# A change to a kernel

A Trainium2 kernel in raw Bass for eight cores. Each change is traced through the code before it is run; then its result is given, and at the end why.

## The inputs

From the reference program:

~~~python
D_MODEL = 1024
BATCH = 2
SEQ = 8192
DEPTH = 2
DEC_BATCH = 16
DEC_SEQ = 2048
PAST_LEN = 128
POOL_WIDTH = D_MODEL
N_POOL_GROUPS = 4
POOL_GROUP = POOL_WIDTH // N_POOL_GROUPS
POOL_WINDOWS = (2, 4, 8, 16)
CONV_WIDTH = D_MODEL
CONV_K = 3
IN_COLS = POOL_WIDTH + 3 * CONV_WIDTH + 2 * D_MODEL
FFN_HIDDEN = ((8 * D_MODEL // 3 + 255) // 256) * 256
EPS = 1e-6
kernel_name = "hybrid_pool_shortconv_encoder"
def setup_inputs(seed: int = 0) -> dict:
    key = jax.random.key(seed)
    ks = jax.random.split(key, 16)
    f32 = jnp.float32
    x_prompt = jax.random.normal(ks[0], (BATCH, SEQ, D_MODEL), f32)
    x_sample = jax.random.normal(ks[1], (DEC_BATCH, DEC_SEQ, D_MODEL), f32)
    w_in = jax.random.normal(ks[2], (DEPTH, D_MODEL, IN_COLS), f32) * D_MODEL ** -0.5
    pool_w = jax.random.normal(ks[3], (DEPTH, N_POOL_GROUPS, POOL_GROUP, POOL_GROUP), f32) * POOL_GROUP ** -0.5
    pool_scale = 1.0 + 0.1 * jax.random.normal(ks[4], (DEPTH, POOL_WIDTH), f32)
    conv_w = jax.random.normal(ks[5], (DEPTH, CONV_K, CONV_WIDTH), f32) * CONV_K ** -0.5
    w_out = jax.random.normal(ks[6], (DEPTH, D_MODEL, D_MODEL), f32) * D_MODEL ** -0.5
    w_ffn_gate = jax.random.normal(ks[7], (DEPTH, D_MODEL, FFN_HIDDEN), f32) * D_MODEL ** -0.5
    w_ffn_up = jax.random.normal(ks[8], (DEPTH, D_MODEL, FFN_HIDDEN), f32) * D_MODEL ** -0.5
    w_ffn_down = jax.random.normal(ks[9], (DEPTH, FFN_HIDDEN, D_MODEL), f32) * FFN_HIDDEN ** -0.5
    g_pre_mix = 1.0 + 0.05 * jax.random.normal(ks[10], (DEPTH, D_MODEL), f32)
    g_post_mix = 1.0 + 0.05 * jax.random.normal(ks[11], (DEPTH, D_MODEL), f32)
    g_pre_ffn = 1.0 + 0.05 * jax.random.normal(ks[12], (DEPTH, D_MODEL), f32)
    g_post_ffn = 1.0 + 0.05 * jax.random.normal(ks[13], (DEPTH, D_MODEL), f32)
    return {"x_prompt": x_prompt, "x_sample": x_sample, "w_in": w_in, "pool_w": pool_w,
            "pool_scale": pool_scale, "conv_w": conv_w, "w_out": w_out, "w_ffn_gate": w_ffn_gate,
            "w_ffn_up": w_ffn_up, "w_ffn_down": w_ffn_down, "g_pre_mix": g_pre_mix,
            "g_post_mix": g_post_mix, "g_pre_ffn": g_pre_ffn, "g_post_ffn": g_post_ffn}
~~~

## The kernel

This version passes the check below. Parts that the changes do not touch are left out, as marked.

~~~python
import contextlib
import numpy as np
import concourse.bass as bass
import concourse.mybir as mybir
from concourse.bass_utils import run_bass_kernel_spmd
F32 = mybir.dt.float32
BF16 = mybir.dt.bfloat16
AF = mybir.ActivationFunctionType
ALU = mybir.AluOpType
NCORES = 8
D = 1024
KC = 8
FF = 2816
JC = 22
DEPTH = 2
PAD = 8
HALO = 16
SEG = 2048
UW = SEG + 2 * HALO
BLK = 516
BLK_HALF = BLK // 2
JH = JC // 2
JW = JH * 128
WX = BLK + 2 * PAD
WIN = (2, 4, 8, 16)
EPS = 1e-6
# ... lines 27 to 38 stand in the diff
QUARTER = {1: 1, 2: 2, 4: 3}
NSUM = 4
# ... lines 41 to 47 stand in the diff
FULL = {"vc": KC, "gb": KC, "od": KC, "gu": JC, "dc": 2 * KC}
AC_OF = {"wo": 0, "pp": 0, "x2": 1, "dn": 2}
RS_OF = {"wo": 0, "dn": 0, "pp": 1, "nd": 1, "x2": 1}
# ... lines 51 to 62 left out
PH = _phases()
NPH = len(PH)
def halves(w):
    return 1 if w <= 512 else 2
class Order:
    def __init__(self, plan):
        self.steps = []
        self.num = {}
# ... lines 71 to 81 left out
        self.copied = {}
# ... lines 83 to 85 left out
        self.bank = {}
        self.before = {}
# ... lines 88 to 100 left out
        self.credit = None
# ... lines 102 to 115 left out
    def load(self, kind, l, i, use, off=0, nel=None, keep=True):
# ... lines 117 to 134 left out
        kind, l, i, off0, nel, keep = self.plan[u]
# ... lines 136 to 159 left out
        self.units.append(dict(kind=kind, l=l, i=i, cast=cast, pos=pos, parts=parts, at=at, store=store,
                               former=sorted(set(former)), source=self.copied.get(key)))
# ... lines 162 to 179 left out
        self.bank[me] = b
        self.before[me] = [self.tenant[b + h] for h in range(n)]
# ... lines 182 to 193 left out
    def defer(self, nmm, steps, tag):
        self.waiting.append([nmm, list(steps), tag])
# ... lines 196 to 202 left out
    def drain(self, tag):
        while any(it[2] == tag for it in self.waiting):
            self.run_step()
    def tick(self, nmm, parts=1):
# ... lines 207 to 215 left out
        while self.waiting and self.waiting[0][0] <= 0 and self.credit >= 1:
            self.run_step()
            self.credit -= 1
        self.credit = min(self.credit, 1)
# ... lines 220 to 234 left out
    def square(self, name, p, k):
        if k > 0:
            self.take_sq(name, p, k)
        else:
            self.ac_before[name, p] = self.ac_user[AC_OF[name]]
            self.ac_user[AC_OF[name]] = (name, p)
        self.counted("sq_" + name, p, k)
    def norm(self, name, p, w):
# ... lines 243 to 256 left out
    def prep_squares(self, p):
        return [lambda: self.put("edge", p)] + [(lambda k=k: self.square("pp", p, k)) for k in range(KC)]
    def prep_steps(self, p):
        w = PH[p][5] + 2 * PAD
        return ([None] * 3 + [lambda: self.norm("pp", p, w)] + [None] * 2
                + [(lambda k=k: self.counted("hm", p, k)) for k in range(KC)])
# ... lines 263 to 274 left out
    def convert(self, *after):
        if self.todo and self.converting:
# ... lines 277 to 280 left out
            if k == "dc":
                for m in QUARTER.values():
                    self.copied["dc", 1, 4 * i + m] = ("cv", q % NCV, n)
            else:
                self.copied[k, 1, i] = ("cv", q % NCV, n)
# ... lines 286 to 298 stand in the diff
                if part == 2:
                    for m in SUM_AT.values():
                        self.copied["dd", l, NSUM * c + m] = ("wq", 0, 16 * (q + 1))
# ... lines 302 to 322 left out
    def gates(self, p, c, un, fresh=True, hook=None):
# ... lines 324 to 337 left out
        if not hook:
            self.group("b", p, c, n=n)
# ... lines 340 to 346 stand in the diff
        for c in range(KC + 1):
            if c < KC:
# ... lines 349 to 351 left out
    def chain_mix(self, p):
        def first():
            self.norm("wo", p, PH[p][5])
        def step(k):
# ... lines 356 to 358 left out
            if k >= 2:
                if p == 0:
                    self.counted("sq_x0", p, k - 2)
                else:
                    self.square("x2", p, k - 2)
        def second():
            self.norm("x2", p, PH[p][5])
        def store():
            if p < NPH - 1:
                self.put("x_store", p)
        def done():
            if p + 2 < NPH:
# ... lines 371 to 377 stand in the diff
        def first():
            self.norm("dn", p, PH[p][5])
        def step(k):
            self.counted("of_mul", p, k)
            if p == NPH - 1:
# ... lines 383 to 386 left out
    def w_out(self, p):
        l, w = PH[p][0], PH[p][5]
        for c in range(KC):
            un = self.load("od", l, c, ("od", p, c))
            self.group("wo", p, c, n=halves(w))
            self.release(un, "wo", p, c)
# ... lines 393 to 402 stand in the diff
        norm = []
        self.drain(("m", p))
        for i, j in enumerate(j for q in range(JH) for j in (q, q + JH)):
            un = self.load("gu", l, j, ("gu", p, j), keep=p > 3 or j % 3 == p - 1)
            self.group("g", p, j, n=halves(w))
            self.group("up", p, j, n=halves(w))
# ... lines 409 to 428 stand in the diff
                for h in range(2):
                    i = 4 * (c % 4) + ((1, 2), (0, 3))[c // 4][h]
                    us.append(self.load("dc", 0, i, ("dc", p, c, h), keep=p > 3 or i % 3 == p - 1))
                self.group("dc", p, c, n=halves(w), mm=JC)
                for un in us:
                    self.release(un, "dc", p, c)
                self.counted("of_copy", p, c)
                self.square("dn", p, c)
                self.weight_sums(p, JC + c)
# ... lines 438 to 474 left out
    def first_two(self):
# ... lines 476 to 507 left out
        self.w_out(0)
        for v in range(len(tail) + 1):
            if v < len(tail):
                front(*tail[v])
            if v > 0:
                gates(*tail[v - 1])
# ... lines 514 to 524 stand in the diff
            self.mixer(p)
            if p + 1 < NPH:
                self.defer(0, self.prep_squares(p + 1), ("s", p + 1))
                self.defer(0, self.prep_steps(p + 1), ("p", p + 1))
            self.gate_up(p - 1, True)
# ... lines 530 to 532 left out
        self.gate_up(NPH - 1)
# ... lines 534 to 540 left out
    def wait_ge(self, sem, value):
        if self.had.get(sem.name, 0) < value:
            self.had[sem.name] = value
            self.e.wait_ge(sem, value)
# ... lines 545 to 554 left out
def build_nc():
# ... lines 556 to 565 left out
    yout = nc.dram_tensor("yout", [3, 128, KC, SEG], F32, kind="ExternalOutput").ap()
    x1 = nc.dram_tensor("x1", [3, 128, KC, UW], F32, kind="Internal").ap()
    wcs = nc.dram_tensor("wcs", [DEPTH, 4, 128, 2048], BF16, kind="Internal").ap()
    full = {"vc": wvc, "gb": wgb, "od": wod, "gu": wgu, "dc": wqd.rearrange("l c q p n -> l (c q) p n"), "pt": wpt, "pw": pwd}
    half = {k: nc.dram_tensor("h" + k, [DEPTH, n, 128, UNIT[k]], BF16, kind="Internal").ap()
            for k, n in FULL.items()}
    half["dd"] = nc.dram_tensor("hdd", [DEPTH, 4 * NSUM, 128, JW], BF16, kind="Internal").ap()
    first_pass = Order(None)
    order = Order(first_pass.asked)
    steps, num, units = order.steps, order.num, order.units
    with contextlib.ExitStack() as es:
        def sb(name, shape, dt):
            return es.enter_context(nc.sbuf_tensor(name, shape, dt))
        x_ts = [sb(f"x_t{i}", [128, KC, WX], F32) for i in range(2)]
# ... lines 580 to 587 stand in the diff
        sgt = [sb(f"sg{i}", [128, BLK], F32) for i in range(NSG)]
        sqt = [sb(f"sq{i}", [128, WX], BF16) for i in range(NSQ)]
        acs = [sb(f"ac{i}", [128, WX], F32) for i in range(3)]
        sms = [sb(f"sm{i}", [128, WX], BF16) for i in range(3)]
        rss = [sb(f"rs{i}", [128, WX], F32) for i in range(2)]
# ... lines 593 to 595 left out
        onef = sb("onef", [128, 1], F32)
        epst = sb("epst", [128, 1], F32)
        cs = sb("cs", [128, NCONST], F32)
# ... lines 599 to 609 stand in the diff
            return hid[:, first:second + 1:second - first, 0:w]
        def sem(name):
            return es.enter_context(nc.semaphore(name))
        made = {k: sem("made_" + k) for k in ("v", "c", "u", "ga", "gb", "b", "pt", "wo", "g", "up", "dc", "dn", "nm",
# ... lines 614 to 619 left out
        glu_step, om_scaled, hf_made, of_scaled = (
            sem("glu_step"), sem("om_scaled"), sem("hf_made"), sem("of_scaled"))
        first_summed, halves_summed, part_summed = sem("first_summed"), sem("halves_summed"), sem("part_summed")
        hm_made, edges_done, squared_v, x_added_v, x_last_v = (
            sem("hm_made"), sem("edges_done"), sem("squared_v"), sem("x_added_v"), sem("x_last_v"))
        gated, sum_added, x_added, x_last_p = sem("gated"), sem("sum_added"), sem("x_added"), sem("x_last_p")
# ... lines 626 to 631 left out
        y_added = [sem(f"y_added{i}") for i in range(4)]
# ... lines 633 to 636 left out
        wc_stored = [sem(f"wc_stored{i}") for i in range(2)]
# ... lines 638 to 712 left out
        def of_whole(p, k):
            if p < PS:
                return [(out_step, out_steps["of_copy", p, k])]
# ... lines 716 to 721 stand in the diff
            if user[0] == "v":
                return of_whole(user[1], user[2] + 4)[0]
            if user[0] == "g":
                return glu_step, 2 * num["glu", *user[1:]]
            return mix_step, 3 * num["mix", *user[1:]]
        def sq_freed(user):
            if user[0] == "nd":
                return made["nd"], num[user]
# ... lines 730 to 745 left out
        def x_updated(p, k):
            if (p, k) in x_add_v:
                return x_added_v, x_add_v[p, k]
            return x_added, x_add_p[p, k]
# ... lines 750 to 758 left out
        def cc(i):
            return cs[:, i:i + 1]
# ... lines 761 to 764 left out
        def bank(*tenant, w):
            n = len(order.before[tenant])
            return pv(order.bank[tenant], n, w // n)
        def sv(ap, n):
            return ap if n == 1 else ap.rearrange("p (t n) -> p t n", t=n)
# ... lines 770 to 783 left out
        def tensor_program(e):
# ... lines 785 to 791 left out
            for s in steps:
                kind = s[0]
                if kind in ("v", "c", "u", "ga", "gb", "b"):
# ... lines 795 to 822 left out
                    if h == n - 1:
                        mm.then_inc(made[kind], 1)
                elif kind == "pt":
# ... lines 826 to 836 left out
                    mm.then_inc(made["pt"], 1)
                elif kind == "wo":
# ... lines 839 to 849 left out
                    if h == n - 1:
                        mm.then_inc(made["wo"], 1)
                elif kind in ("g", "up"):
# ... lines 853 to 865 left out
                    if h == n - 1:
                        mm.then_inc(made[kind], 1)
                elif kind == "dc":
                    p, c, h = s[1:]
                    ow = PH[p][5]
                    n = halves(ow)
                    w = ow // n
                    us = [order.unit_of["dc", p, c, i] for i in range(2)]
                    bank_ready(("dc", p, c), h)
                    weights_ready(us[0])
                    weights_ready(us[1])
                    pe.wait_ge(glu_step, 2 * num["glu", p, JC - 3])
                    for j in range(JC):
                        if j == JC - 2:
                            pe.wait_ge(glu_step, 2 * num["glu", p, JC - 1])
                        mm = e.matmul(pv(order.bank["dc", p, c] + h, 1, w), lhsT=wt(us[j // JH], j % JH * 128),
                                      rhs=hid_c[:, j, h * w:h * w + w], start=(j == 0), stop=(j == JC - 1))
                    if h == n - 1:
                        mm.then_inc(made["dc"], 1)
                elif kind == "dn":
                    p, c, m = s[1:]
                    w = PH[p][5] // 2
                    u = order.unit_of["dn", p, c, m]
                    if m in ON:
                        pe.wait_ge(*part_done(p, c, ON[m]))
                    else:
                        bank_ready(("dn", p, c, m), 0)
                    weights_ready(u)
                    if m == 1:
                        pe.wait_ge(glu_step, 2 * num["glu", p, JH - 1])
                    elif m == 5:
                        pe.wait_ge(first_summed, num["hs1", p, JH - 1])
                    elif m in (2, 3):
                        pe.wait_ge(glu_step, 2 * num["glu", p, JC - 1])
                    else:
                        pe.wait_ge(halves_summed, 2 * num["hs2", p, JH - 1])
# ... lines 902 to 905 left out
                    mm.then_inc(made["dn"], 1)
                elif kind == "nm":
# ... lines 908 to 911 left out
                    if name == "x2" and p == 0:
# ... lines 913 to 916 left out
                        mm.then_inc(made["nm"], 1)
                    else:
# ... lines 919 to 924 left out
                        if h == n - 1:
                            mm.then_inc(made["nm"], 1)
                elif kind == "nd":
# ... lines 928 to 938 left out
                    mm.then_inc(made["nd"], 1)
        def scalar_program(e):
            act = Engine(e)
            def square(name, p, k, src, w, n, s):
                if k == 0:
                    if order.ac_before[name, p] is not None:
                        act.wait_ge(*ac_freed(order.ac_before[name, p]))
                    dst = acct[name]
                else:
                    if order.sq_before[name, p, k] is not None:
                        act.wait_ge(*sq_freed(order.sq_before[name, p, k]))
                    dst = sqt[order.sq[name, p, k]]
                e.activation(out=sv(dst[:, 0:w], n), in_=src, func=AF.Square).then_inc(squared, 1)
            for s in steps:
                kind = s[0]
                if kind == "cv_copy":
# ... lines 955 to 957 left out
                    act.wait_ge(made["v"], num["v", p, c])
# ... lines 959 to 964 left out
                elif kind == "up_copy":
# ... lines 966 to 968 left out
                    act.wait_ge(made["u"], num["u", p, c])
# ... lines 970 to 977 left out
                elif kind == "conv":
# ... lines 979 to 985 left out
                    e.activation(out=T(T_YB[(f - 1) % 2], o0, o1), in_=T(T_CV[(f - 1) % 2], o0, o1), func=AF.Copy,
                                 scale=cc(PH[p][0] * 64 + 48 + c)).then_inc(yb_begun, 1)
                elif kind == "sig":
                    user = s[1:]
                    what, p, c = user
# ... lines 991 to 994 left out
                    act.wait_ge(made[what], num[what, p, c])
# ... lines 996 to 1004 left out
                elif kind == "pt_copy":
                    l, g, kp = s[1:]
                    b = order.bank["pt", l, g, kp]
                    act.wait_ge(made["pt"], num["pt", l, g, kp])
                    if l == 1:
                        act.wait_ge(made["wo"], num["wo", g + 2, KC - 1])
                        if g > 1:
                            act.wait_ge(copies["wc"][g % 2], order.copied["cs", 1, g - 2][2])
                    dst = staged(l, g).rearrange("p h (k c) -> p h k c", k=KC)[:, :, 2 * kp:2 * kp + 2, :]
                    e.activation(out=dst, in_=pv(b, 1, 512).rearrange("p (k h c) -> p h k c", k=2, h=2),
                                 func=AF.Copy).then_inc(pt_copied, 1)
                elif kind == "part_a":
                    p, c, m = s[1:]
                    w = PH[p][5] // 2
                    act.wait_ge(made["dn"], num["dn", p, c, m])
                    if m == 1:
                        if order.sg_before["t", p, c] is not None:
# ... lines 1022 to 1029 stand in the diff
                    q, p = s[1:]
                    l, c, part = order.chunks[q]
                    lo, hi = QCUT[part]
                    at = (1, 0) if p == 0 else (min(p + 1, NPH - 1), KC - 1)
# ... lines 1034 to 1042 left out
                    act.wait_ge(q_summed, 6 * (q + 1))
                    e.dma_start(out=half["dd"][l, NSUM * c:NSUM * c + NSUM, :, lo:hi].rearrange("s p n -> p s n"),
                                in_=quarter_sums(hi - lo)).then_inc(q_stored, 16)
# ... lines 1046 to 1063 stand in the diff
                    k = i // 2 + (4 if i % 2 == 0 else 0)
# ... lines 1065 to 1071 stand in the diff
                    square(name, p, c, bank("wo" if name == "wo" else "dc", p, c, w=ow), ow, halves(ow), s)
                elif kind == "sq_pp":
                    p, k = s[1:]
# ... lines 1075 to 1078 left out
                    square("pp", p, k, x_ts[p % 2][:, k, 0:hw], hw, 1, s)
                elif kind == "sq_x2":
                    p, k = s[1:]
                    ow = PH[p][5]
                    act.wait_ge(*x_updated(p, k))
                    square("x2", p, k, x_ts[p % 2][:, k, PAD:PAD + ow], ow, 1, s)
                elif kind == "sq_x0":
                    p, k = s[1:]
                    ow = PH[p][5]
                    act.wait_ge(*x_updated(p, k))
# ... lines 1089 to 1099 left out
                elif kind == "rstd":
# ... lines 1101 to 1103 left out
                    dst = rst[name][:, 0:w]
                    if name == "nd":
                        act.wait_ge(made["nd"], num["nd", p])
                        src = bank("nd", p, w=w)
                    else:
                        act.wait_ge(made["nm"], num["nm", name, p])
# ... lines 1110 to 1116 left out
                    e.activation(out=dst, in_=dst, func=AF.Exp, scale=-0.5).then_inc(rstd_step, 1)
                elif kind == "x_load":
# ... lines 1119 to 1129 left out
                    else:
                        for q in range(NPH // 2):
                            if PH[q][1] == u:
                                act.wait_ge(x_out[q % 2], 16 * (q // 2 + 1))
                                for i in range(4):
                                    act.wait_ge(y_added[i], 16 * (q + 1))
# ... lines 1136 to 1140 left out
                elif kind == "x_store":
                    p = s[1]
                    l, u, first, last, a, ow = PH[p]
                    for k in range(KC):
                        act.wait_ge(*x_updated(p, k))
                    dst = x1[u][:, :, a + HALO:a + HALO + ow] if l == 0 else yout[u][:, :, a:a + ow]
                    e.dma_start(out=dst, in_=x_ts[p % 2][:, :, PAD:PAD + ow]).then_inc(x_out[p % 2], 16)
                elif kind == "x_last":
                    p, k = s[1:]
                    if k % 2 == 0:
                        l, u, first, last, a, ow = PH[p]
                        act.wait_ge(x_last_p, k // 2 + 1)
                        e.dma_start(out=yout[u][:, k, a:a + ow],
                                    in_=x_ts[p % 2][:, k, PAD:PAD + ow]).then_inc(y_out[k], 16)
        def vector_program(e):
# ... lines 1156 to 1158 left out
            for s in steps:
# ... lines 1160 to 1171 left out
                elif kind == "cv_mul":
# ... lines 1173 to 1175 left out
                    dve.wait_ge(made["c"], num["c", p, c])
# ... lines 1177 to 1179 left out
                elif kind == "conv":
# ... lines 1181 to 1188 left out
                    e.scalar_tensor_tensor(out=T(yb, o0, o1), in0=T(cv, o0 - 1, o1 - 1), scalar=cc(cb + 40 + c),
                                           in1=T(yb, o0, o1), op0=ALU.mult, op1=ALU.add).then_inc(conv_step, 1)
                    dve.wait_ge(conv_step, 2 * f - 1)
                    e.scalar_tensor_tensor(out=T(yb, o0, o1), in0=T(cv, o0 + 1, o1 + 1), scalar=cc(cb + 56 + c),
                                           in1=T(yb, o0, o1), op0=ALU.mult, op1=ALU.add).then_inc(conv_step, 1)
                elif kind == "window":
# ... lines 1195 to 1204 left out
                    for i, (lo, hi, d0, d1) in enumerate(window_levels(o0, o1, g)):
# ... lines 1206 to 1208 left out
                        e.tensor_tensor(out=T(nx, lo, hi), in0=T(cur, lo - d0, hi - d0), in1=T(cur, lo + d1, hi + d1),
                                        op=ALU.add).then_inc(window_step, 1)
# ... lines 1211 to 1213 left out
                    for side in window_edges(p):
                        at = o0 - a if side == 0 else o1 - (a + ow - SEG) - 8
                        dve.wait_ge(window_step, n_windows)
                        e.tensor_tensor(out=T(cur, at, at + 8), in0=T(cur, at, at + 8),
                                        in1=cs[:, cor + 8 * side:cor + 8 * side + 8], op=ALU.mult).then_inc(window_step, 1)
                        n_windows += 1
                    dve.wait_ge(window_step, n_windows)
                    e.scalar_tensor_tensor(out=T(up, o0, o1), in0=T(up, o0, o1), scalar=float(-WIN[g]),
                                           in1=T(cur, o0, o1), op0=ALU.mult, op1=ALU.add).then_inc(window_step, 1)
                    n_windows += 1
                elif kind == "mix":
# ... lines 1225 to 1230 left out
                    dve.wait_ge(made["b"], num["b", p, c])
# ... lines 1232 to 1239 left out
                    if p > 1:
                        dve.wait_ge(made["wo"], num["wo", p - 1, KC - 1])
                        for g in range(max(0, p - 3)) if p < 8 else ():
                            dve.wait_ge(wc_stored[g % 2], order.copied["cs", 1, g][2])
                    e.tensor_tensor(out=m_of(p)[:, c, 0:ow], in0=ga[:, 0:ow], in1=gb[:, 0:ow],
                                    op=ALU.add).then_inc(mix_step, 1)
                elif kind == "glu":
                    p, j = s[1:]
                    ow = PH[p][5]
                    n = halves(ow)
                    tmp = sv(sgt[order.sg["g", p, j]][:, 0:ow], n)
                    dve.wait_ge(sig_step, 3 * num["sig", "g", p, j])
                    e.tensor_tensor(out=tmp, in0=bank("g", p, j, w=ow), in1=tmp, op=ALU.mult).then_inc(glu_step, 1)
                    dve.wait_ge(made["up"], num["up", p, j])
                    dve.wait_ge(glu_step, 2 * num[s] - 1)
# ... lines 1255 to 1260 stand in the diff
                        dve.wait_ge(made["dn"], num["dn", p - 1, 3, 3])
                    if p < PS:
                        e.tensor_tensor(out=sv(hid_c[:, j, 0:ow], n), in0=bank("up", p, j, w=ow), in1=tmp,
                                        op=ALU.mult).then_inc(glu_step, 1)
                    else:
                        w = ow // 2
                        q = j % JH
                        if j < JH:
                            if p > PS or q > 0:
                                dve.wait_ge(halves_summed, 2 * num["hs2", *((p, q - 1) if q else (p - 1, JH - 1))])
                            dst = hpair(hslot(1, q), NSLOT - 1, w)
                        else:
                            dst = hpair(hslot(2, q), hslot(3, q), w)
                        src = bank("up", p, j, w=ow)
                        e.tensor_tensor(out=dst, in0=src if n == 2 else sv(src, 2), in1=sv(tmp if n == 1 else
                                        sgt[order.sg["g", p, j]][:, 0:ow], 2), op=ALU.mult).then_inc(glu_step, 1)
                elif kind == "hs1":
                    p, q = s[1:]
                    w = PH[p][5] // 2
                    dve.wait_ge(glu_step, 2 * num["glu", p, q])
                    e.tensor_tensor(out=hid[:, hslot(5, q), 0:w], in0=hid[:, NSLOT - 1, 0:w],
                                    in1=hid[:, hslot(1, q), 0:w], op=ALU.subtract).then_inc(first_summed, 1)
                elif kind == "hs2":
                    p, q = s[1:]
                    w = PH[p][5] // 2
                    dve.wait_ge(glu_step, 2 * num["glu", p, q + JH])
# ... lines 1287 to 1293 left out
                elif kind == "part_v":
# ... lines 1295 to 1299 left out
                    dve.wait_ge(made["dn"], num["dn", p, c, m])
                    if m == 6:
                        dve.wait_ge(*part_done(p, c, 1))
                        dst, other = u, p1
                    elif m == 7:
                        dve.wait_ge(*part_done(p, c, 1))
                        if order.sg_before["v", p, c] is not None:
                            dve.wait_ge(*sg_freed(order.sg_before["v", p, c]))
# ... lines 1308 to 1320 stand in the diff
                    if k % 2 and p == 0:
                        hw = PH[p][5] + 2 * PAD
                        src = x_ts[p][:, k, 0:hw]
# ... lines 1324 to 1328 left out
                elif kind == "edge":
                    p = s[1]
                    l, u, first, last, a, ow = PH[p]
                    if l == 1:
                        xt, hw = x_ts[p % 2], ow + 2 * PAD
                        for side in window_edges(p):
# ... lines 1335 to 1339 left out
                            else:
                                dve.wait_ge(consts_in, 16)
                                e.tensor_scalar_mul(out=xt[:, :, lo:lo + PAD], in0=xt[:, :, lo:lo + PAD],
                                                    scalar1=cc(CB_MASK + side)).then_inc(edges_done, 1)
                            n_edges += 1
                elif kind == "hm":
# ... lines 1346 to 1354 left out
                    e.scalar_tensor_tensor(out=hm_of(p)[:, k, 0:hw], in0=x_ts[p % 2][:, k, 0:hw],
                                           scalar=cc(PH[p][0] * 64 + k), in1=rst["pp"][:, 0:hw], op0=ALU.mult,
                                           op1=ALU.mult).then_inc(hm_made, 1)
                elif kind == "om_mul":
                    p, k = s[1:]
# ... lines 1360 to 1366 stand in the diff
                    if (p, k) in x_add_v:
# ... lines 1368 to 1374 stand in the diff
                    dve.wait_ge(rstd_step, 2 * num["rstd", "x2", p])
                    dve.wait_ge(*x_updated(p, k))
                    if p > 0:
                        dve.wait_ge(made["up"], num["up", p - 1, JC - 1])
                    e.scalar_tensor_tensor(out=hf_t[:, k, 0:ow], in0=x_ts[p % 2][:, k, PAD:PAD + ow],
                                           scalar=cc(PH[p][0] * 64 + 16 + k), in1=rst["x2"][:, 0:ow], op0=ALU.mult,
                                           op1=ALU.mult).then_inc(hf_made, 1)
                elif kind == "of_mul":
                    p, k = s[1:]
                    ow = PH[p][5]
# ... lines 1385 to 1391 stand in the diff
                    if k % 2:
                        ow = PH[p][5]
# ... lines 1394 to 1400 stand in the diff
                kind = s[0]
                if kind == "gate_y":
# ... lines 1403 to 1410 left out
                elif kind in ("sq_wo", "sq_x2", "sq_dn", "sq_pp"):
# ... lines 1412 to 1415 left out
                    dst = sumt[name] if k == KC - 1 else acct[name]
# ... lines 1417 to 1419 left out
                    if k == KC - 1 and order.ac_before[name, p] is not None:
                        pool.wait_ge(made["nm"], num["nm", *order.ac_before[name, p]])
                    e.tensor_tensor(out=dst[:, 0:w], in0=acct[name][:, 0:w], in1=sqt[order.sq[name, p, k]][:, 0:w],
                                    op=ALU.add).then_inc(sum_added, 1)
                elif kind == "x_add":
                    p, k = s[1:]
                    if (p, k) in x_add_p:
# ... lines 1427 to 1433 stand in the diff
                        ow = PH[p][5]
# ... lines 1435 to 1441 stand in the diff
                    pool.wait_ge(of_scaled, num["of_mul", p, 2 * i + 1])
                    pool.wait_ge(x_out[p % 2], 16 * (p // 2 + 1))
                    if l == 0:
# ... lines 1445 to 1451 stand in the diff
                    lo, hi = QCUT[order.chunks[q][2]]
                    a21, a11, a12, a22 = (T(i, 0, hi - lo) for i in range(4))
# ... lines 1454 to 1458 left out
                    e.tensor_tensor(out=out[:, 0, :], in0=a21, in1=a22, op=ALU.add).then_inc(q_summed, 1)
                    pool.wait_ge(q_summed, 6 * q + 2)
                    e.tensor_tensor(out=a22, in0=a21, in1=a22, op=ALU.add).then_inc(q_summed, 1)
# ... lines 1462 to 1466 left out
                elif kind == "convert":
# ... lines 1468 to 1471 left out
                    else:
                        pool.wait_ge(made["up"], num[after])
                    if q >= NCV:
                        pool.wait_ge(w_converted[q % NCV], 16 * (q // NCV))
                    if k == "dc":
                        dst, src = half[k][1, 4 * i + 1:4 * i + 4], full[k][1, 4 * i + 1:4 * i + 4]
                    else:
                        dst, src = half[k][1, i], full[k][1, i]
                    e.dma_start(out=dst, in_=src).then_inc(w_converted[q % NCV], 16)
                elif kind == "load" and units[s[1]]["cast"]:
                    u = s[1]
                    un = units[u]
                    for v in un["former"]:
                        pool.wait_ge(made[order.freed[v][0]], num[order.freed[v]])
# ... lines 1486 to 1492 left out
        def sync_program(e):
            sp = Engine(e)
            for s in steps:
                kind = s[0]
                if kind == "start":
                    e.dma_start(out=cs[:], in_=cst[:]).then_inc(consts_in, 16)
# ... lines 1499 to 1504 left out
                elif kind == "load" and not units[s[1]]["cast"]:
                    u = s[1]
                    un = units[u]
                    for v in un["former"]:
                        sp.wait_ge(made[order.freed[v][0]], num[order.freed[v]])
# ... lines 1510 to 1524 left out
                elif kind == "wc":
                    l, g = s[1:]
                    sp.wait_ge(pt_copied, num["pt_copy", l, g, 3])
                    e.dma_start(out=wcs[l, g].rearrange("p (h n) -> p h n", h=2),
                                in_=staged(l, g)).then_inc(wc_stored[g % 2], 16)
                elif kind == "x_last":
                    p, k = s[1:]
                    if k % 2:
                        l, u, first, last, a, ow = PH[p]
                        sp.wait_ge(x_last_v, k // 2 + 1)
                        e.dma_start(out=yout[u][:, k, a:a + ow],
                                    in_=x_ts[p % 2][:, k, PAD:PAD + ow]).then_inc(y_out[k], 16)
            for i in range(2):
                sp.wait_ge(x_out[i], 16 * ((NPH - i) // 2))
            for i in range(4):
                sp.wait_ge(y_added[i], 16 * (NPH - 1))
# ... lines 1541 to 1604 left out
    for kind in range(2):
# ... lines 1606 to 1629 left out
    for core in range(NCORES):
# ... lines 1631 to 1651 left out
    for core in range(NCORES):
# ... lines 1653 to 1661 left out
~~~

## The check

Each version is built for the chip and then run in the instruction-level simulator with its race detector on. The run must end, and the outputs must be finite and agree with the reference within bounds. A version can fail by a data race, a semaphore race, a deadlock, NaN or inf, wrong values, a read of memory that it has not written, or a refusal by the build. The simulator fills memory that was never written with NaN and refuses most reads of bytes that still belong to an earlier tile. The race detector takes semaphore waits and drains, with what follows from them, as order. Queue order serves between TensorE's matmuls and transposes, except in the row-tile case below; on another engine it does not order a compute instruction's write after an earlier compute instruction's read, whatever the distance. It also counts as data races, when nothing orders them, two engines on one PSUM bank and 32-partition quadrant, reads included; two matmuls from different row tiles of one tiling mode into one bank and quadrant; and two Pool instructions in which different Q7 cores both read or both write the same 16 partitions, the cores being counted from each operand's start partition. A wait on an engine's compute instruction covers its earlier compute instructions. Most reads of SBUF or PSUM bytes last written under another tensor's name are refused, padding included.

## Change 1, to the kernel above

~~~diff
--- before.py
+++ after.py
@@ -27,12 +27,12 @@
 CB_MASK = 128
 CB_CORR = 130
 NCONST = CB_CORR + 2 * 4 * 16
-RING = 17152
+RING = 25344
 NW = 20
 NCV = 8
 NSG = 5
 NSQ = 3
-PS = 5
+PS = 6
 SEQ = ((0, 1), (0, 5), (0, 2), (0, 6), (0, 4), (1, 1), (0, 7), (1, 6), (1, 5), (0, 3), (1, 2), (1, 7), (1, 4), (2, 1),
        (2, 6), (2, 5), (1, 3), (2, 2), (2, 7), (2, 4), (3, 1), (3, 6), (3, 5), (2, 3), (3, 7), (3, 2), (3, 4), (3, 3))
 ON = {2: 1, 7: 6, 3: 5}
@@ -41,7 +41,7 @@
 AMID = 6
 SUM_AT = {5: 0, 6: 1, 7: 2, 3: 3}
 QCUT = ((0, 512), (512, 1024), (1024, JW))
-QPER = (1, 2, 3, 3, 3) + 6 * (2,)
+QPER = 12 * (2,)
 HGRP = {1: 0, 2: 1, 3: 2, 5: 3, 6: 4, 7: 5, 4: 6}
 NSLOT = 7 * JH + 1
 UNIT = {"vc": 2048, "gb": 3072, "cs": 1024, "od": 1024, "gu": 2048, "dd": JW, "dc": JW, "pt": 2048, "pw": 512}
@@ -286,13 +286,13 @@
     def weight_sums(self, p, i):
         per = QPER[p] if p < len(QPER) else 0
         for n in range(per):
-            if i == 9 * n + 1:
+            if i == 13 * n + 1:
                 self.chunk_of[p, n] = self.n_chunk
                 self.put("q_load", self.n_chunk, p)
                 self.n_chunk += 1
-            if i == 9 * n + 9:
+            if i == 13 * n + 9:
                 self.counted("q_sum", self.chunk_of[p, n])
-            if i == 9 * n + 11:
+            if i == 13 * n + 12:
                 q = self.chunk_of[p, n]
                 self.put("q_store", q)
                 l, c, part = self.chunks[q]
@@ -340,7 +340,7 @@
         if fresh:
             self.release(un, "b", p, c)
         self.counted("mix", p, c)
-        if c % 2 == 0:
+        if 0 < c < 7:
             self.convert("mix", p, c)
     def mixer(self, p):
         l = PH[p][0]
@@ -371,7 +371,7 @@
                 self.put("x_load", p + 2)
         adds = [(lambda k=k: step(k)) for k in range(KC + 2)]
         norm = ([second, None, None] + [(lambda k=k: self.counted("hf", p, k)) for k in range(KC)] + [None] * 4 + [done])
-        if p < 2:
+        if p == 0:
             return [first, None, None] + adds + [store, None, None], norm
         return [first, None, None] + [f for a in adds for f in (a, None)] + [store], norm
     def chain_ffn(self, p):
@@ -393,10 +393,10 @@
             self.counted("om_copy", p, c)
             self.square("wo", p, c)
         adds, norm = self.chain_mix(p)
-        if p < 2:
-            self.defer(40 if p else 8, adds + norm, ("m", p))
+        if p == 0:
+            self.defer(8, adds + norm, ("m", p))
         else:
-            self.defer(40, adds, ("m", p))
+            self.defer(40, adds, ("a", p))
             return norm
     def gate_up(self, p, amid=False):
         l, w = PH[p][0], PH[p][5]
@@ -409,20 +409,23 @@
             self.release(un, "up", p, j)
             self.take_sg("g", p, j)
             self.counted("sig", "g", p, j)
-            if i in (3, 10, 17):
+            if i == 2:
                 self.convert("up", p, j)
             self.counted("glu", p, j)
             if p >= PS:
                 self.counted("hs1" if j < JH else "hs2", p, j % JH)
             self.weight_sums(p, i)
-            if amid and i == AMID:
+            if amid and i == (AMID if p else 2):
                 self.drain(("s", p + 2))
                 norm = self.w_out(p + 1)
+                if p == 0:
+                    self.defer(0, self.prep_squares(2) + self.prep_steps(2), ("p", 2))
         if amid:
             self.defer(0, norm, ("m", p + 1))
     def down(self, p):
         l, w = PH[p][0], PH[p][5]
         self.drain(("f", p - 1))
+        self.drain(("a", p + 1))
         if p < PS:
             for c in range(KC):
                 us = []
@@ -514,11 +517,9 @@
     def body(self):
         self.put("start")
         self.first_two()
-        self.defer(150, self.prep_squares(2) + self.prep_steps(2), ("p", 2))
-        self.gate_up(0)
-        self.w_out(1)
+        self.credit = 0
+        self.gate_up(0, True)
         self.down(0)
-        self.credit = 0
         for p in range(2, NPH):
             self.drain(("p", p))
             self.converting = 4 <= p < 12
@@ -580,8 +581,7 @@
         hm_t = sb("hm_t", [128, KC, WX], BF16)
         hf_t = sb("hf_t", [128, KC, BLK], BF16)
         m_t = sb("m_t", [128, KC, BLK], BF16)
-        om_t = sb("om_t", [128, KC, BLK], F32)
-        of_t = sb("of_t", [128, KC, BLK], F32)
+        out_t = sb("out_t", [128, KC, BLK], F32)
         hid = sb("hid", [128, NSLOT, BLK_HALF], BF16)
         ring = sb("ring", [128, RING], BF16)
         tm = sb("tm", [128, 8, WX], F32)
@@ -599,11 +599,11 @@
         ones = sb("ones", [128, 128], BF16)
         psw = sb("psw", [128, DEPTH * KC], F32)
         ps = es.enter_context(nc.psum_tensor("ps", [128, 8 * 512], F32))
-        stage = of_t[:, :, :].bitcast(BF16)
         hid_flat = hid[:, :, :].rearrange("p j n -> p (j n)")
         hid_c = hid_flat[:, 0:JC * BLK].rearrange("p (j n) -> p j n", j=JC)
         hm1 = hid_flat[:, 0:KC * WX].rearrange("p (k n) -> p k n", k=KC)
         m0 = hid_c[:, 9:9 + KC, :]
+        stage = hid_flat[:, 17 * BLK:17 * BLK + KC * 1024].rearrange("p (k n) -> p k n", k=KC)
         def hslot(m, q):
             return HGRP[m] * JH + q
         def hpair(first, second, w):
@@ -716,6 +716,8 @@
             if k < 4:
                 return [part_done(p, k, 2), part_done(p, k, 3)]
             return [part_done(p, k - 4, max((4, 5), key=lambda m: num["part_v", p, k - 4, m]))]
+        def out_free(p, k):
+            return x_updated(p + 1, k) if p + 1 < NPH else (y_added[k // 2], 16 * p)
         def sg_freed(user):
             if user[0] == "t":
                 return part_done(*user[1:], 3)
@@ -1022,8 +1024,8 @@
                             act.wait_ge(*sg_freed(order.sg_before["t", p, c]))
                         dst = sgt[order.sg["t", p, c]][:, 0:w]
                     else:
-                        act.wait_ge(y_added[c // 2], 16 * p)
-                        dst = of_t[:, c, 0:w]
+                        act.wait_ge(*out_free(p, c))
+                        dst = out_t[:, c, 0:w]
                     e.activation(out=dst, in_=pv(order.bank["dn", p, c, 1], 1, w),
                                  func=AF.Copy).then_inc(part_copied, 1)
                 elif kind == "q_load":
@@ -1046,18 +1048,15 @@
                 elif kind in ("om_copy", "of_copy"):
                     p, c = s[1:]
                     ow = PH[p][5]
-                    what, dst = ("wo", om_t) if kind == "om_copy" else ("dc", of_t)
+                    what = "wo" if kind == "om_copy" else "dc"
                     act.wait_ge(made[what], num[what, p, c])
-                    if kind == "om_copy":
-                        if p > 0:
-                            act.wait_ge(*x_updated(p - 1, c))
-                    elif p == 0:
-                        act.wait_ge(made["u"], num["u", 1, 0])
-                        for g in (0, 1):
-                            act.wait_ge(wc_stored[g], order.copied["cs", 0, g][2])
-                    else:
-                        act.wait_ge(y_added[c // 2], 16 * p)
-                    e.activation(out=sv(dst[:, c, 0:ow], halves(ow)), in_=bank(what, p, c, w=ow),
+                    if kind == "of_copy":
+                        act.wait_ge(*out_free(p, c))
+                    elif p == 1:
+                        act.wait_ge(*x_updated(0, c))
+                    elif p > 1:
+                        act.wait_ge(y_added[c // 2], 16 * (p - 1))
+                    e.activation(out=sv(out_t[:, c, 0:ow], halves(ow)), in_=bank(what, p, c, w=ow),
                                  func=AF.Copy).then_inc(out_step, 1)
                 elif kind == "sq_dn" and s[1] >= PS:
                     p, i = s[1:]
@@ -1065,7 +1064,7 @@
                     ow = PH[p][5]
                     for signal in of_whole(p, k):
                         act.wait_ge(*signal)
-                    square("dn", p, i, of_t[:, k, 0:ow], ow, 1, s)
+                    square("dn", p, i, out_t[:, k, 0:ow], ow, 1, s)
                 elif kind in ("sq_wo", "sq_dn"):
                     name, p, c = s[0][3:], s[1], s[2]
                     ow = PH[p][5]
@@ -1255,6 +1254,8 @@
                     if p == 0:
                         dve.wait_ge(*hm_all(1))
                         dve.wait_ge(made["wo"], num["wo", 0, KC - 1])
+                        for g in (0, 1):
+                            dve.wait_ge(wc_stored[g], order.copied["cs", 0, g][2])
                     elif p <= PS:
                         dve.wait_ge(made["dc"], num["dc", p - 1, KC - 1])
                     else:
@@ -1308,13 +1309,13 @@
                         dst, other = v, p1
                     elif m in (5, 4):
                         dve.wait_ge(*part_done(p, c, 7))
-                        dve.wait_ge(y_added[(c + 4) // 2], 16 * p)
-                        dst = of_t[:, c + 4, w:2 * w] if m == 5 else of_t[:, c + 4, 0:w]
+                        dve.wait_ge(*out_free(p, c + 4))
+                        dst = out_t[:, c + 4, w:2 * w] if m == 5 else out_t[:, c + 4, 0:w]
                         other = v
                     else:
                         dve.wait_ge(*part_done(p, c, 6))
-                        dve.wait_ge(y_added[c // 2], 16 * p)
-                        dst, other = of_t[:, c, w:2 * w], u
+                        dve.wait_ge(*out_free(p, c))
+                        dst, other = out_t[:, c, w:2 * w], u
                     e.tensor_tensor(out=dst, in0=src, in1=other, op=ALU.add).then_inc(part_summed, 1)
                 elif kind == "sq_nd":
                     p, k = s[1:]
@@ -1360,7 +1361,7 @@
                     ow = PH[p][5]
                     dve.wait_ge(rstd_step, 2 * num["rstd", "wo", p])
                     dve.wait_ge(out_step, out_steps["om_copy", p, k])
-                    e.scalar_tensor_tensor(out=om_t[:, k, 0:ow], in0=om_t[:, k, 0:ow], scalar=cc(PH[p][0] * 64 + 8 + k),
+                    e.scalar_tensor_tensor(out=out_t[:, k, 0:ow], in0=out_t[:, k, 0:ow], scalar=cc(PH[p][0] * 64 + 8 + k),
                                            in1=rst["wo"][:, 0:ow], op0=ALU.mult, op1=ALU.mult).then_inc(om_scaled, 1)
                 elif kind == "x_add":
                     p, k = s[1:]
@@ -1368,7 +1369,7 @@
                         ow = PH[p][5]
                         xk = x_ts[p % 2][:, k, PAD:PAD + ow]
                         dve.wait_ge(om_scaled, num["om_mul", p, k])
-                        e.tensor_tensor(out=xk, in0=xk, in1=om_t[:, k, 0:ow], op=ALU.add).then_inc(x_added_v, 1)
+                        e.tensor_tensor(out=xk, in0=xk, in1=out_t[:, k, 0:ow], op=ALU.add).then_inc(x_added_v, 1)
                 elif kind == "hf":
                     p, k = s[1:]
                     ow = PH[p][5]
@@ -1385,7 +1386,7 @@
                     dve.wait_ge(rstd_step, 2 * num["rstd", "dn", p])
                     for signal in of_whole(p, k):
                         dve.wait_ge(*signal)
-                    e.scalar_tensor_tensor(out=of_t[:, k, 0:ow], in0=of_t[:, k, 0:ow], scalar=cc(PH[p][0] * 64 + 24 + k),
+                    e.scalar_tensor_tensor(out=out_t[:, k, 0:ow], in0=out_t[:, k, 0:ow], scalar=cc(PH[p][0] * 64 + 24 + k),
                                            in1=rst["dn"][:, 0:ow], op0=ALU.mult, op1=ALU.mult).then_inc(of_scaled, 1)
                 elif kind == "x_last":
                     p, k = s[1:]
@@ -1394,7 +1395,7 @@
                         xk = x_ts[p % 2][:, k, PAD:PAD + ow]
                         dve.wait_ge(of_scaled, num["of_mul", p, k])
                         dve.wait_ge(*x_updated(p, k))
-                        e.tensor_tensor(out=xk, in0=xk, in1=of_t[:, k, 0:ow], op=ALU.add).then_inc(x_last_v, 1)
+                        e.tensor_tensor(out=xk, in0=xk, in1=out_t[:, k, 0:ow], op=ALU.add).then_inc(x_last_v, 1)
         def gpsimd_program(e):
             pool = Engine(e)
             for s in steps:
@@ -1427,7 +1428,7 @@
                         ow = PH[p][5]
                         xk = x_ts[p % 2][:, k, PAD:PAD + ow]
                         pool.wait_ge(om_scaled, num["om_mul", p, k])
-                        e.tensor_tensor(out=xk, in0=xk, in1=om_t[:, k, 0:ow], op=ALU.add).then_inc(x_added, 1)
+                        e.tensor_tensor(out=xk, in0=xk, in1=out_t[:, k, 0:ow], op=ALU.add).then_inc(x_added, 1)
                 elif kind == "x_last":
                     p, k = s[1:]
                     if k % 2 == 0:
@@ -1435,7 +1436,7 @@
                         xk = x_ts[p % 2][:, k, PAD:PAD + ow]
                         pool.wait_ge(of_scaled, num["of_mul", p, k])
                         pool.wait_ge(*x_updated(p, k))
-                        e.tensor_tensor(out=xk, in0=xk, in1=of_t[:, k, 0:ow], op=ALU.add).then_inc(x_last_p, 1)
+                        e.tensor_tensor(out=xk, in0=xk, in1=out_t[:, k, 0:ow], op=ALU.add).then_inc(x_last_p, 1)
                 elif kind == "y_add":
                     p, i = s[1:]
                     l, u, first, last, a, ow = PH[p]
@@ -1445,7 +1446,7 @@
                         dst = x1[u][:, 2 * i:2 * i + 2, a + HALO:a + HALO + ow]
                     else:
                         dst = yout[u][:, 2 * i:2 * i + 2, a:a + ow]
-                    e.dma_start(out=dst, in_=of_t[:, 2 * i:2 * i + 2, 0:ow],
+                    e.dma_start(out=dst, in_=out_t[:, 2 * i:2 * i + 2, 0:ow],
                                 accum_op=ALU.add).then_inc(y_added[i], 16)
                 elif kind == "q_sum":
                     q = s[1]
~~~

### Trace

1. Hunks in order.
- RING grows by 8192 bf16; PS 5→6.
- QPER becomes twelve 2s.
- `weight_sums` trips move to 13n+1, 13n+9 and 13n+12.
- Convert points move in `gates` and `gate_up`.
- `chain_mix` and the end of `w_out`: only p = 0 keeps adds and norm together; other phases defer adds as ("a", p).
- `gate_up(0, True)` now calls `w_out(1)` at i = 2, then defers the phase 2 preparation; `down` drains ("a", p+1).
- `om_t` and `of_t` become `out_t`; `stage` moves into `hid`.
- `out_free` is new, with waits in part_a, of_copy and part_v; om_copy gets waits of its own; `glu` gains wc_stored waits; the remaining hunks are renames.

2. Space. `om_t` took 8·516·4 = 16512 bytes per partition. The ring gains 8192·2 = 16384 bytes. The net is 128 bytes less, so a layout that fitted still fits.

3. `stage` range. `hm1` covers `hid_flat` elements 0 to 8·532 = 4256. `m0` covers rows 9 to 16 of `hid_c`: 4644 to 17·516 = 8772. `stage` covers 8772 to 8772+8192 = 16964. `hid` holds 78·258 = 20124, so the three are disjoint and inside. `staged(l, g)` is left out, but its consumers need [128, 2, 1024] blocks, and eight rows of 1024 hold four of them.

4. Who ends the life of `stage`? The removed of_copy(0) block carried `made["u"], num["u", 1, 0]` and two wc_stored waits. The first overwriter is now glu(0, j). It waits `hm_all(1)`, `made["wo"]` for (0, 7), and now both wc_stored values. Is the u(1, 0) wait lost? glu(0, 0) overwrites elements 0 to 511 of `hid_flat`, which are `hm1`, the moving data of phase 1's projections. For that overwrite, already present before the change, `hm_all(1)` is there to cover the last of these, u(1, 0) included. Its definition is left out, but the need is the same. TensorE matmuls complete in program order, as the Trainium skill's TensorE page states, so a later matmul's signal covers earlier ones. The wc DMA itself waited on `pt_copied`, so the ACT writes are ordered too.

5. Do waits for g = 0 and 1 cover groups 2 and 3? The semaphores are shared by parity. The removed code relied on the same two values to overwrite every row of the whole buffer, so each must be the last layer 0 store of its parity. The added glu lines stand directly under `if p == 0:`, hence on each j. No gap.

6. `out_t` rotation. The order is om(p+1) inside `gate_up(p)`, then of(p) in `down(p)`, then om(p+2).
- om_copy(1, c) waits `x_updated(0, c)`.
- of_copy(0, c) waits `x_updated(1, c)`.
- om_copy(2, c) waits y_added[c//2] ≥ 16, the y_add of phase 0.
- om_copy(7, c) waits 16·6, y_adds 0 to 5, so of(5) has left.
- of(N-2) waits `x_updated(N-1)`; of(N-1) falls to y_added 16·(N-1), y_adds 0 to N-2.

Each wait names the buffer's latest reader.

7. Other readers of `out_t`. For p ≥ 6, sq_dn reads it on ACT, and om_copy(p+2) writes on ACT; queue order does not serve there. The chain square → Pool sum → nm → rstd → of_mul → y_add → y_added does order it. part_a and both part_v branches wait `out_free` on the row they write: c, c+4, c. DMA completion is taken at full multiples of 16, as the DMA page requires.

8. Can these waits deadlock? of_copy(p) on ACT needs x_add(p+1), whose norm also uses ACT. `down(p)` begins with `self.drain(("a", p + 1))`, so these steps stand before it in every stream. For p = 0, a(1) is queued in `gate_up(0)` and drained likewise.

9. om_copy(p+1) needs y_add(p-1), in the tag ("f", p-1). If that chain's rstd were placed after om_copy on ACT, the engine would hang. Before `w_out(p+1)`, `drain(("s", p + 2))` runs, and s(p+2) was deferred after f(p-1). The `waiting` list is appended and its head is tested, so f(p-1) precedes. For the last `w_out(N-1)` no s tag exists; f(N-3) must be emptied by ticks in the last mixer's 48 projection groups and the first seven gate_up trips. The credit added per tick is in left-out lines; the chain is eleven steps, so this likely closes, though the printed lines do not settle it.

10. Start-up order. After `w_out(1)` the queue is a(1), p(2), m(1). On Pool, the last square of a chain waits for the nm of its accumulator's former user; `AC_OF` gives dn a slot of its own, so sq_dn(0, 7) waits for no nm. So sq_pp(2) does not stand behind such a wait of sq_dn(0, 7), and by the queue nm pp(2) is ahead of nm x2(1) on TensorE. About 38 group ticks after i = 2 and 8 larger ones in `down(0)` are there to run the 24 of a(1) and 9 steps of squares. At one step per tick they suffice. rss[1] keeps its earlier order: hm(2), then x2(1).

11. Weight sums. Two chunks in each of phases 0 to 5 give 12, four columns by three parts: all of layer 0 before phase 6, the new PS. Phases 6 to 11 give layer 1. Trips: n = 0 load 1, sum 9, store 12; n = 1 load 14, sum 22, store 25. Loads still follow the former store.

12. Who calls trips 22 and 25? For p < PS, `self.weight_sums(p, JC + c)` gives 22 to 29. For p of 6 to 11 the call would stand in the split branch of `down`, which is left out. Before, phases from 5 on ended at trip 20, inside `gate_up`, so that branch was never needed. If it lacks the call, layer 1 sums would be missing. This cannot be decided from the printed lines.

13. Convert. Per phase, mix gives six and gate_up one, 7; before it was four and three, 7. The total is unchanged.

14. Weighing. No printed line shows a fault. The riskiest new access is om_copy(p) overwriting `out_t` of phase p-2, closed by `act.wait_ge(y_added[c // 2], 16 * (p - 1))`; glu over `stage` is closed by the moved wc_stored waits. What remains open is the unseen split branch of step 12 and tick pacing at the last phase. The forecast is a pass.

Verdict before the run: it passes the check (chance of passing: 75 in 100).

### Result

The version failed with a data race.

~~~text
RaceCondition: Single-core race (core 0)
READ(hid) without proper synchronization with prior op WRITE(hid) which is DVE instruction #257, but this READ is only synchronized with DVE instructions through #256.
Prior Instruction I-57627 : DVE TensorTensor out=[dt.bfloat16@hid_set+4644:[[20124, 128], [1, 512]]] in=[dt.float32@ps_set:[[4096, 128], [1, 512]], dt.float32@sg0_set:[[516, 128], [1, 512]]] op=AluOpType.mult  update:S[glu_step]++1
Current Instruction I-9734 :  PE Matmult out=[dt.float32@ps_set+3584:[[4096, 128], [1, 512]]] in=[dt.bfloat16@hid_set+4644:[[20124, 128], [1, 512]], dt.bfloat16@ring_set+7552:[[25344, 128], [1, 128]]] start_tensor_calc=False stop_tensor_calc=False tile_size=(128, 128) tile_position=(0, 0) 
~~~

## Trying a fix

The write is the second multiply of glu(0, 9), as 4644 = 9·516 in `hid_c`. The PE read at hid+4644, with both calc flags False, is then j = 9 of a phase 0 `dc` matmul. `gate_up` makes the columns as 0, 11, 1, 12, ..., 8, 19, 9, 20, 10, 21, yet the first `dc` wait names JC-3 = 19, so columns 9, 20, 10 and 21 are not covered; the next wait stands only at j = 20. Moving `w_out(1)` from between `gate_up(0)` and `down(0)` to i = 2 removed the groups whose waits hid this. Bank 7 now likely comes straight from g(0, 9), freed by DVE #256, one short of #257. The first wait must cover 9, and a wait that covers 10, here the one for the last column, must stand before j = 10 in every unsplit phase. The printed `dn` waits do name late enough columns.

~~~diff
--- before.py
+++ after.py
@@ -877,7 +877,7 @@
                     weights_ready(us[0])
                     weights_ready(us[1])
-                    pe.wait_ge(glu_step, 2 * num["glu", p, JC - 3])
+                    pe.wait_ge(glu_step, 2 * num["glu", p, JC - 2])
                     for j in range(JC):
-                        if j == JC - 2:
+                        if j == JH - 1:
                             pe.wait_ge(glu_step, 2 * num["glu", p, JC - 1])
                         mm = e.matmul(pv(order.bank["dc", p, c] + h, 1, w), lhsT=wt(us[j // JH], j % JH * 128),
~~~

Column 20 is made after column 9, so the first wait covers 0 to 9, and 11 to 20 except 10. The wait for column 21 before j = 10 covers the rest. All these glu steps precede `down(p)` in the step order and need none of its matmuls, so no cycle is added, and no space is used. The open risk is a fault hidden behind this one: the order of the squares and norms after the moved `w_out(1)`, or the unseen split branch. Chance of passing: 72 in 100.

The patched version passed the check.

The run confirms that the `dc` waits were the fault and that no second one was hidden behind it; the patched version was not run on a chip. The patch cures it. The waits are slightly wider than the reads need: columns 0 to 8 now wait for column 20, and columns 10 to 19 wait for column 21, although column 10 is made before it. The report names phase 0 alone; whether the later unsplit phases needed the longer waits rests on left-out lines. That removing the `w_out(1)` groups exposed the race rests on the left-out `bank_ready`, as does the reading of bank 7.

## Why change 1 failed

The deciding rule, from the checker, is that only a semaphore wait or a drain, with what follows from them, orders a PE read after a DVE write. The Trainium skill's architecture overview calls unsynchronised access by independent engines a real hazard, so a chip could read stale rows; not run.

The `dc` waits were as short in the passing kernel. There the bank waits of `self.w_out(1)`, between `self.gate_up(0)` and `self.down(0)`, likely covered the last `glu`.

The trace in hindsight. No step visited the `dc` matmul loop. Step 1 noted that `w_out(1)` now runs at i = 2, and step 10 followed only the step queue from that move, asking nothing about which PE waits had stood between `gate_up(0)` and `down(0)`. Step 14's "No printed line shows a fault" is therefore false, and so is its account of what remains open, which leaves the `dc` reads out.

The producer order in `gate_up` and the waits in `dc` are both printed, and comparing them shows reads without a named wait. Only their protection was unprinted, and for phase 0 the moved call was the plain candidate for it.

Step 3 even computed the start of row 9, but only for `m0`. The doubts left open in steps 9, 10 and 12 are answered for the simulator by the patched version, which keeps those lines and passes.

To carry over. When a block of matmuls is moved from between a producer loop and its consumer, recount which items the consumer's own waits cover in the producer's order, since the moved block's bank waits may have covered the rest.
